# A change to a kernel

A Trainium2 kernel in raw Bass. Each change is traced through the code before it is run; then its result is given, and at the end why.

## The inputs

From the reference program:

~~~python
D_MODEL = 1024
BATCH = 1
SEQ = 1024
DEPTH = 1
CHUNK = 64
Q_BLOCK = 128
SGU_CHUNK = 128
HEAD_DIM = 64
D_ATTN = D_MODEL // 2
N_ATTN_HEADS = D_ATTN // HEAD_DIM
D_SGU = D_MODEL // 2
SGU_GROUP_DIM = 64
N_SGU_GROUPS = D_SGU // SGU_GROUP_DIM
D_MIX = D_ATTN + D_SGU
D_IN = 3 * D_ATTN + N_ATTN_HEADS + 2 * D_SGU
D_FF = -(-8 * D_MODEL // (3 * 256)) * 256
EPS = 1e-6
D_MIX_2 = D_MODEL
SC_WIDTH = D_MIX_2 // 4
SC_GROUPS = 4
SC_KERNEL = 3
GDN_WIDTH = D_MIX_2 // 2
GDN_HEADS = 4
GDN_HEAD_DIM = GDN_WIDTH // GDN_HEADS
GDN_CONV = 4
GDN_CHUNK = 64
SB_WIDTH = D_MIX_2 - SC_WIDTH - GDN_WIDTH
SB_HEADS = 4
SB_HEAD_DIM = SB_WIDTH // SB_HEADS
SB_BLOCK = 128
D_FF_2 = 256 * ((8 * D_MODEL // 3 + 255) // 256)
FFN_CONV = 3
NORM_EPS = 1e-6
SPLIT_SIZES = (SC_WIDTH, SC_WIDTH, SC_WIDTH,
               GDN_WIDTH, GDN_WIDTH, GDN_WIDTH, GDN_WIDTH, GDN_HEADS, GDN_HEADS,
               SB_WIDTH, SB_WIDTH, SB_WIDTH)
_drawn_inputs = setup_inputs
def setup_inputs(seed=0):
    out = dict(first_inputs(seed))
    for name, value in second_inputs(seed + 1).items():
        if name != "x":
            out[name + "_2"] = value
    return out
def setup_inputs(seed=0):
    import zlib
    import numpy as np
    out = dict(_drawn_inputs(seed))
    spreads = {}
    factors = {'sgu_ln_g': 3.972,
     'sgu_ln_b': 8.0,
     'w_gdn_norm_2': 8.0,
     'w_norm_ffn_2': 4.312,
     'w_norm_final_2': 2.784}
    for name, (base, spread) in spreads.items():
        noise = np.random.default_rng([zlib.crc32(name.encode()), seed]).standard_normal(out[name].shape)
        drawn = base * np.exp(spread * noise) if base else spread * noise
        out[name] = __import__('jax').numpy.asarray(drawn.astype(out[name].dtype))
    for name, factor in factors.items():
        out[name] = (out[name] * factor).astype(out[name].dtype)
    return out
~~~

## The kernel

This version passes the check below. Parts that the changes do not touch are left out, as marked.

~~~python
from contextlib import ExitStack
import concourse.bass as bass
from concourse import mybir
ALU = mybir.AluOpType
ACT = mybir.ActivationFunctionType
AX = mybir.AxisListType.X
F32 = mybir.dt.float32
F32R = mybir.dt.float32r
BF16 = mybir.dt.bfloat16
P = 128
S = 1024
D = 1024
NT = S // P
KD = D // P
HALF = 512
NB = 8
EPS = 1e-6
NEG = -1e30
KB = 1024
BASE = 17 * KB
RING = 4
# ... lines 22 to 24 left out
LN_EXP = "natural_log_exp_and_others"
# ... lines 26 to 29 left out
def setup(nc, ctx, a):
    m = Machine()
    m.nc, m.ctx, m.a = nc, ctx, a
    m.at = lambda name, shape, off, dt=F32: nc.alloc_sbuf_tensor_at(name, shape, dt, offset=BASE + int(off * KB))
    m.psum = [ctx.enter_context(nc.psum_tensor(f"bank{b}", [P, HALF], F32)) for b in range(NB)]
    m.ident_b = nc.alloc_sbuf_tensor_at("ident_bf16", [P, P], BF16, offset=BASE + 211200)
    m.later_b = nc.alloc_sbuf_tensor_at("later_keys", [P, P], BF16, offset=BASE + 211456)
    m.xt_hi = m.at("xt_hi", [P, KD, S], 32, F32R)
    m.xt_lo = m.at("xt_lo", [P, KD, S], 64, F32R)
    m.w_raw = m.at("w_raw", [P, RING, HALF], 96)
    m.w_hi = m.at("w_hi", [P, RING, HALF], 104, F32R)
    m.w_lo = m.at("w_lo", [P, RING, HALF], 112, F32R)
    m.ident = m.at("ident", [P, P], 200)
    m.sel = m.at("sel", [8, 8, P], 201)
    m.cols = m.at("cols", [P, 240], 205)
    m.zero = m.at("zero", [P, 1], 206)
    m.eps = m.at("eps", [P, 1], 206.0625)
    m.loaded = [ctx.enter_context(nc.semaphore(f"slice_loaded{u}")) for u in range(RING)]
    m.hi_done = ctx.enter_context(nc.semaphore("slice_hi_done"))
# ... lines 49 to 65 stand in the diff
    return m
ROW = {"mix_norm_g": 0, "out_norm_g": 8, "ffn_norm_g": 16, "w_norm_mix_2": 24, "w_norm_ffn_2": 32,
       "b_s": 40, "w_sconv_2": 48, "w_gdn_conv_2": 54, "w_gdn_norm_2": 102}
ROWS1 = 103
COL_FFC = ROWS1
def load_slices(m, sp, base, first, count, source):
    with sp.Fori(1 if first == 0 else 0, count // RING) as j:
        for u in range(RING):
            sp.wait_ge(m.split, base + first + RING * j + u + 1 - RING)
            dst, src = source(j, u)
            sp.dma_start(dst, src).then_inc(m.loaded[u], 16)
def load_first(m, sp, base, source):
    for u in range(RING):
        if base:
            sp.wait_ge(m.split, base + u + 1 - RING)
        dst, src = source(u)
        sp.dma_start(dst, src).then_inc(m.loaded[u], 16)
def split_slices(m, pool, base, count, start=0):
    r0 = base // RING
    with pool.Fori(start // RING, count // RING) as j:
        for u in range(RING):
            split_slice(m, pool, base + RING * j + u, r0 + j, u, False)
def split_slice(m, pool, n, r, u, fresh):
    zeros = m.zero[:, 0:1].to_broadcast([P, HALF])
    if not fresh:
        pool.wait_ge(m.used, n + 1 - RING)
    pool.wait_ge(m.loaded[u], 16 * r + 16)
    pool.tensor_tensor(m.w_hi[:, u, :], m.w_raw[:, u, :], zeros, ALU.add).then_inc(m.hi_done, 1)
    pool.wait_ge(m.hi_done, n + 1)
    pool.tensor_tensor(m.w_lo[:, u, :], m.w_raw[:, u, :], m.w_hi[:, u, :].bitcast(F32),
                       ALU.subtract).then_inc(m.split, 1)
def split_first(m, pool, base):
    for u in range(RING):
        split_slice(m, pool, base + u, base // RING, u, base == 0)
def columns_of(m, w, col):
    return lambda u: (m.w_raw[:, u, :], w[u * P:(u + 1) * P, col:col + HALF])
def in_turn(m, eng, name):
    sem = m.dve_step if name == "dve" else m.act_step
    def step(ins):
        if name == "dve":
            m.dve_steps += 1
            n = m.dve_steps
        else:
            m.act_steps += 1
            n = m.act_steps
        ins.then_inc(sem, 1)
        eng.wait_ge(sem, n)
    return step
def chunk_products(m, pe, base, chunk, token_major, wait_bank=None):
    for k in range(KD):
        u = k % RING
        pe.wait_ge(m.split, base + k + 1)
        for b in range(NB):
            if k == 0 and wait_bank is not None:
                wait_bank(b)
            if token_major:
                col, tok = slice(0, HALF), slice(b * P, (b + 1) * P)
                pairs = [(m.xt_hi, m.w_hi), (m.xt_hi, m.w_lo), (m.xt_lo, m.w_hi)]
                pairs = [(x[:, k, tok], w[:, u, col]) for x, w in pairs]
            else:
                h, n = b // 4, b % 4
                col, tok = slice(n * P, (n + 1) * P), slice(h * HALF, (h + 1) * HALF)
                pairs = [(m.w_hi, m.xt_hi), (m.w_hi, m.xt_lo), (m.w_lo, m.xt_hi)]
                pairs = [(w[:, u, col], x[:, k, tok]) for w, x in pairs]
            for i, (lhs, rhs) in enumerate(pairs):
                mm = pe.matmul(m.psum[b][:, :], lhs, rhs, start=k == 0 and i == 0, stop=k == KD - 1 and i == 2)
            if b == NB - 1:
                mm.then_inc(m.used, 1)
            elif k == KD - 1:
                mm.then_inc(m.bank_done, 1)
def wait_chunk_bank(m, eng, base, chunk, b):
    if b == NB - 1:
# ... lines 138 to 367 stand in the diff
            act.activation(ln_r[:, :], ln_r[:, :], ACT.Exp, scale=-0.5).then_inc(lnr, 1)
# ... lines 369 to 377 stand in the diff
            for t in range(NT):
                dve.wait_ge(evac, 8 + t + 1)
                step(dve.bn_stats(stats[:, t, :], zv[:, t, :]))
                dve.bn_aggr(mv[:, t, :], stats[:, t, :]).then_inc(stat_done, 1)
            dve.wait_ge(lnr, 1)
            for t in range(NT):
                step(dve.tensor_scalar(zv[:, t, :], zv[:, t, :], mv[:, t, 0:1], ln_r[:, t:t + 1],
                                       ALU.subtract, ALU.mult))
                step(dve.tensor_tensor(zv[:, t, :], zv[:, t, :], lng[:, :], ALU.mult))
# ... lines 387 to 393 stand in the diff
    m.slices += 40
    m.chunks += 5
def mix1_stage(m, zu, zv, v, q, k_, sums_dram, w_sT, first):
    nc = m.nc
    cb = [m.at(f"gate_rows{i}", [P, 2, S], (20, 8)[i]) for i in range(2)]
    sc = m.at("scores", [P, 3, 2, S], 96)
    pt = [[m.at(f"probs_t_low{a}", [P, 4, HALF], 136 + 8 * a) for a in range(2)],
          [m.at(f"probs_t_high{a}", [P, 8, HALF], (48, 80)[a]) for a in range(2)]]
# ... lines 402 to 404 left out
    ls, rl, m0, mx = (m.at(n, [P, 64], 6 + i / 4) for i, n in enumerate(("sums", "inv_sums", "min0", "row_min")))
    ss, ra, ones = m.at("mix_ss", [P, 2, NT], 7), m.at("mix_rstd", [P, 2, NT], 200.75), m.at("ones_col", [P, 2], 7.25)
    junk = m.at("sgu_squares", [P, HALF], 18)
# ... lines 408 to 418 left out
    def width(u, c):
# ... lines 420 to 426 left out
    qk, scored, expd, turned = m.sem("qk"), m.sem("scored"), m.sem("probs"), m.sem("probs_turned")
    pta, ptd, pv, inv = m.sem("probs_t_act"), m.sem("probs_t_dve"), m.sem("pv"), m.sem("inv_done")
    rows, rows_in, attn_out = m.sem("inv_spread"), m.sem("inv_rows_in"), m.sem("attn_out")
# ... lines 430 to 433 left out
    with nc.Block() as block:
        @block.sync
        def _(sp):
            for hp in range(4):
                for a in range(2):
                    if hp >= 2:
                        sp.wait_ge(scored, at_piece[(8 * (hp - 2) + 7, 1, 1)] + 1)
                    sp.dma_start(cb[hp % 2][:, a, :], sums_dram[2 * hp + a:2 * hp + a + 1, :].to_broadcast([P, S]))\
                      .then_inc(in_cb[hp % 2], 16)
            sp.wait_ge(turned, NG)
            load_first(m, sp, m.slices, first)
        @block.tensor
        def _(pe):
# ... lines 447 to 464 left out
            def turn(u):
                hp, i = units[u]
                for a in range(2):
                    pe.wait_ge(expd, 2 * u + a + 1)
                    for g in range(1 + i // 4):
                        n = at_group[(u, a, g)]
                        if n >= 2:
                            if groups[n - 2][2] == 0:
                                pe.wait_ge(pta, copied(n - 2, "act"))
                            else:
                                pe.wait_ge(ptd, copied(n - 2, "dve"))
                        else:
                            pe.wait_ge(sgu_out, 8)
                        for j in range(4 * g, min(i + 1, 4 * g + 4)):
                            mm = pe.transpose(m.psum[4 + n % 2][:, (j % 4) * P:(j % 4 + 1) * P],
                                              sc[:, u % 3, a, j * P:(j + 1) * P], m.ident[:, :])
                        mm.then_inc(turned, 1)
            def values(hh):
                hp, high = hh // 2, 1 - hh % 2
# ... lines 484 to 543 left out
        def _(dve):
# ... lines 545 to 550 left out
            def score(u):
# ... lines 552 to 557 left out
                for c in banks_of(u):
                    c0, c1 = width(u, c)
                    for a in range(2):
# ... lines 561 to 563 left out
                        low = -10 * NEG
                        if c0:
                            dve.wait_ge(scored, n - 1)
                            low = m0[:, 2 * u + a:2 * u + a + 1]
# ... lines 568 to 623 left out
        def _(act):
            def exps(u):
                hp, i = units[u]
                n = (i + 1) * P
                for a in range(2):
                    act.wait_ge(scored, at_piece[(u, a, banks_of(u)[-1])] + 1)
                    act.activation(sc[:, u % 3, a, 0:n], sc[:, u % 3, a, 0:n], ACT.Exp, scale=-1.0,
                                   bias=mx[:, 2 * u + a:2 * u + a + 1],
                                   accum_out=ls[:, 2 * u + a:2 * u + a + 1]).then_inc(expd, 1)
            def copies(u):
                hp, i = units[u]
                high = 1 if i >= 4 else 0
# ... lines 636 to 649 left out
            def high(hh):
                hp, half = hh // 2, 1 - hh % 2
                act.wait_ge(attn_out, hh + 1)
                act.activation(m.xt_hi[:, hp, half * HALF:(half + 1) * HALF], attn[:, hh % 2, :], ACT.Identity,
                               scale=m.cols[:, go + hp:go + hp + 1]).then_inc(a_hi, 1)
# ... lines 655 to 691 left out
        def _(pool):
            for hh in range(8):
                hp, half = hh // 2, 1 - hh % 2
                tok = slice(half * HALF, (half + 1) * HALF)
                pool.wait_ge(attn_out, hh + 1)
                if hh:
                    pool.wait_ge(a_sq, hh)
                pool.tensor_tensor(sq[:, :], attn[:, hh % 2, :], m.cols[:, go + hp:go + hp + 1].to_broadcast([P, HALF]),
                                   ALU.mult).then_inc(a_prod, 1)
                pool.wait_ge(a_prod, hh + 1)
                pool.wait_ge(a_hi, hh + 1)
                pool.tensor_tensor(m.xt_lo[:, hp, tok], sq[:, :], m.xt_hi[:, hp, tok].bitcast(F32),
                                   ALU.subtract).then_inc(a_lo, 1)
                if hp:
                    pool.wait_ge(a_lo, hh + 1)
                    pool.tensor_tensor(sq[:, :], attn[:, hh % 2, :], attn[:, hh % 2, :], ALU.mult).then_inc(sq_one, 1)
                    pool.wait_ge(sq_one, hh - 1)
                    pool.tensor_tensor(sq_acc[:, tok], sq_acc[:, tok], sq[:, :], ALU.add).then_inc(a_sq, 1)
                else:
                    pool.tensor_tensor(sq_acc[:, tok], attn[:, hh % 2, :], attn[:, hh % 2, :], ALU.mult).then_inc(a_sq, 1)
            split_first(m, pool, m.slices)
# ... lines 713 to 715 left out
def mlp_stage(m, tag, w_out, scales, load_x, gcol, w_up, w_down, x_sb, conv, gain, store, next_gcol=None, first=None):
    nc = m.nc
    base, c0 = m.slices, m.chunks
# ... lines 719 to 723 left out
    PAD = 2
    big_hi, big_lo = m.at("big_hi" + tag, [P, 12, HALF], 0, F32R), m.at("big_lo" + tag, [P, 12, HALF], 152, F32R)
    scaled = m.at("scaled" + tag, [P, 4, D], 184)
# ... lines 727 to 732 left out
    junk = m.at("mlp_squares" + tag, [P, 4, D], 176)
    g = m.at("gain" + tag, [P, D], 192.0625)
    ss, rs = m.at("mlp_ss" + tag, [P, 3, NT], 200.5), m.at("mlp_rstd" + tag, [P, 3, NT], 200.625)
    up_v = w_up.rearrange("k (s n) -> k s n", s=2)
    evac, in_x = m.sem("proj_evac" + tag), m.sem("proj_x" + tag)
    filled = m.sem("proj_filled" + tag)
    sq, logd, rdone = m.sem("mlp_square" + tag), m.sem("mlp_log" + tag), m.sem("mlp_rstd_done" + tag)
    scl, turned, t_hi, t_lo = (m.sem(n + tag) for n in ("mlp_scaled", "mlp_turned", "mlp_hi", "mlp_lo"))
# ... lines 741 to 1060 left out
            def low(n, bank, gc):
                h, k = (n // KD) % 2, n % KD
                tok = slice(h * HALF, (h + 1) * HALF)
                dve.wait_ge(t_hi, n + 1)
                dve.scalar_tensor_tensor(m.xt_lo[:, k, tok], m.psum[bank][:, :], m.cols[:, gc + k:gc + k + 1],
                                         m.xt_hi[:, k, tok].bitcast(F32), ALU.mult, ALU.subtract).then_inc(t_lo, 1)
# ... lines 1067 to 1222 left out
HG = 4
def proj2_stage(m, sc, qkv, gz, sqk, sv, gates):
    nc, a = m.nc, m.a
    base, c0 = m.slices, m.chunks
# ... lines 1227 to 1232 left out
    bias_in, rows, turned, cleared = m.sem("gate_bias_in"), m.sem("gate_rows"), m.sem("gate_cols"), m.sem("gate_bias_zero")
    in_small, evac, f_split, f_done, f_evac = (m.sem(n) for n in ("in_ab", "p2_evac", "ab_split", "ab_done", "ab_evac"))
# ... lines 1235 to 1250 left out
        def _(sp):
            sp.dma_start(wf[:, :, :], w[:, 2816:2824].rearrange("(k p) n -> p k n", p=P)).then_inc(in_small, 16)
            sp.wait_ge(cleared, 1)
            sp.dma_start(col8[0:4, 0:1], a["gdn_dt_bias_2"].rearrange("a h -> h a")).then_inc(bias_in, 16)
            sp.dma_start(col8[0:4, 1:2], a["gdn_a_log_2"].rearrange("a h -> h a")).then_inc(bias_in, 16)
            for c in range(NC):
                col = pieces[c][0][0]
                if len(pieces[c]) == 1:
                    load_slices(m, sp, base, 8 * c, 8, lambda j, u: (
                        m.w_raw[:, u, :], w[bass.ds((j * RING + u) * P, P), col:col + HALF]))
                else:
                    apart = pieces[c][1][0] - col
                    before = apart - 256
                    load_slices(m, sp, base, 8 * c, 8, lambda j, u: (
                        m.w_raw[:, u, :].rearrange("p (s n) -> p s n", s=2),
                        w[bass.ds((j * RING + u) * P, P), col - before:col - before + 2 * apart]
                        .rearrange("p (s n) -> p s n", s=2)[:, :, before:apart]))
            sp.wait_ge(in_small, 16)
            sp.wait_ge(bias_in, 32)
        @block.gpsimd
        def _(pool):
            pool.memset(col8[:, :], 0.0).then_inc(cleared, 1)
            pool.wait_ge(in_small, 16)
            pool.tensor_tensor(wf_hi[:, :, :], wf[:, :, :], m.zero[:, 0:1].unsqueeze(2).to_broadcast([P, KD, 8]),
                               ALU.add).then_inc(f_split, 1)
            pool.wait_ge(f_split, 1)
            pool.tensor_tensor(wf_lo[:, :, :], wf[:, :, :], wf_hi[:, :, :].bitcast(F32), ALU.subtract).then_inc(f_split, 1)
            split_slices(m, pool, base, 8 * NC, RING)
# ... lines 1279 to 1405 left out
SBD = 64
# ... lines 1407 to 1419 left out
    at = m.at
# ... lines 1421 to 1430 left out
    made = m.sem("delta_masks")
# ... lines 1432 to 1795 left out
def read_stage(m, q_, k_, v_, t_at, gz, sc, sqk, sv, first):
# ... lines 1797 to 1800 left out
    junk = m.at("delta_squares", [P, P], 194)
    ss, rs = m.at("delta_ss", [P, NT, HG], 200.5), m.at("delta_rs", [P, NT, HG], 200.75)
    svt = m.at("sv_t", [P, NT, 4, SBD], 186)
    tri, allm, keep, mneg = (m.at(n, [P, P], 184 + i / 2) for i, n in enumerate(("tri", "minus_ones", "keep", "not_before")))
    zc, sp, acc, A = (m.at(n, [P, 4, HALF], 120 + 8 * i) for i, n in enumerate(("z_capped", "softplus", "later", "weights")))
    gn = ROW["w_gdn_norm_2"]
    pe_s, dve_s, act_s = m.sem("scan_pe"), m.sem("scan_dve"), m.sem("scan_out")
    zero_state, rs_done, scaled, gated = (m.sem(n) for n in ("scan_state_zero", "scan_rs", "gate_scaled", "gate_done"))
    sc_hi, g_turn, g_hi, g_lo = (m.sem(f"gather_{n}") for n in ("conv_hi", "turned", "hi", "lo"))
    made, turned, values_in = m.sem("sb_made"), m.sem("sb_t"), m.sem("sb_values")
# ... lines 1811 to 1823 left out
    with nc.Block() as block:
        @block.sync
        def _(sp_):
            load_first(m, sp_, m.slices, first)
        @block.gpsimd
        def _(pool):
# ... lines 1830 to 1838 left out
            pool.affine_select(out=mneg[:, :], in_=mneg[:, :], compare_op=ALU.is_gt, fill=NEG, base=0,
                               pattern=[[1, P]], channel_multiplier=-1).then_inc(made, 1)
# ... lines 1841 to 1937 left out
        def _(dve):
# ... lines 1939 to 1952 left out
            for n in range(2):
                dve.wait_ge(turned, n + 1)
                for c in range(2):
                    ins = dve.tensor_copy(svt[:, 4 * c:4 * c + 4, 2 * n:2 * n + 2, :],
# ... lines 1957 to 1968 left out
            def softplus(p):
                for u, h, bank, g, b in units(p):
                    c0 = cols(g, b)
                    dve.wait_ge(logged, u + 1)
                    ins = dve.tensor_tensor(sp[:, h, c0:HALF], sp[:, h, c0:HALF], m.psum[bank][:, c0:HALF], ALU.max)
# ... lines 1974 to 1994 left out
            def output_low(p):
                g, b, q = steps[p]
                if b == 0:
                    tok = slice(g * HALF, (g + 1) * HALF)
                    dve.wait_ge(y_hi, 2 * g + q + 1)
                    dve.tensor_tensor(m.xt_lo[:, 6 + q, tok], m.psum[6 + q][:, :], m.xt_hi[:, 6 + q, tok].bitcast(F32),
                                      ALU.subtract).then_inc(y_lo, 1)
            def gate_low(i):
# ... lines 2003 to 2005 left out
                dve.scalar_tensor_tensor(m.xt_lo[:, 2 + k, tok], m.psum[turn_bank(i)][:, :], m.cols[:, gn:gn + 1],
                                         m.xt_hi[:, 2 + k, tok].bitcast(F32), ALU.mult, ALU.subtract).then_inc(g_lo, 1)
# ... lines 2008 to 2025 left out
        def _(act):
            act.preload_act_table_set(LN_EXP)
            for c in range(NT):
                for h in range(HG):
# ... lines 2030 to 2034 left out
                    act.activation(junk[:, :], m.psum[4 + h][:, 0:P], ACT.Square, accum_out=ss[:, c, h:h + 1]).then_inc(act_s, 1)
            act.wait_ge(act_s, 4 * NT)
            act.activation(rs[:, :, :], ss[:, :, :], ACT.Ln, scale=1.0 / P, bias=m.eps[:, 0:1]).then_inc(rs_done, 1)
            act.wait_ge(rs_done, 1)
            act.activation(rs[:, :, :], rs[:, :, :], ACT.Exp, scale=-0.5).then_inc(rs_done, 1)
            for k in range(2):
                act.activation(m.xt_hi[:, k, :], sc[:, k, :], ACT.Copy).then_inc(sc_hi, 1)
            def logs(p):
                for u, h, bank, g, b in units(p):
                    c0 = cols(g, b)
                    act.wait_ge(capped, u + 1)
                    act.activation(zc[:, h, c0:HALF], zc[:, h, c0:HALF], ACT.Exp).then_inc(exped, 1)
                for u, h, bank, g, b in units(p):
# ... lines 2048 to 2051 left out
                    act.activation(sp[:, h, c0:HALF], zc[:, h, c0:HALF], ACT.Ln, bias=1.0).then_inc(logged, 1)
            def weights(p):
                for u, h, bank, g, b in units(p):
# ... lines 2055 to 2058 left out
                    act.activation(A[:, h, c0:HALF], m.psum[bank][:, c0:HALF], ACT.Exp).then_inc(weighed, 1)
            def output_high(p):
                g, b, q = steps[p]
                if b == 0:
                    act.wait_ge(added, 2 * p + 2)
                    act.activation(m.xt_hi[:, 6 + q, g * HALF:(g + 1) * HALF], m.psum[6 + q][:, :], ACT.Copy).then_inc(y_hi, 1)
            def gate_high(i):
                h, k = i // 4, i % 4
                act.wait_ge(g_turn, i + 1)
                act.activation(m.xt_hi[:, 2 + k, h * HALF:(h + 1) * HALF], m.psum[turn_bank(i)][:, :], ACT.Identity,
                               scale=m.cols[:, gn:gn + 1]).then_inc(g_hi, 1)
# ... lines 2070 to 2079 left out
                    output_high(p - 1)
            output_high(L - 1)
            for i in range(4, 8):
                gate_high(i)
def by_tile(ap):
    return ap.rearrange("(t p) n -> p t n", p=P)
def whole(tile):
    return lambda t, c0, c1: tile[:, t, c0:c1]
# ... lines 2088 to 2105 stand in the diff
              False, a["final_norm_g"], x_dram, ROW["w_norm_mix_2"], columns_of(m, a["w_mix_in_2"][0], 0))
    sc = m.at("sc", [P, 6, S], 0)
    qkv = m.at("qkv", [P, 12, S], 120)
    gz = m.at("gz", [P, NT, 512], 168)
    sqk, sv = m.at("sqk", [P, 4, S], 8), m.at("sv", [P, 2, S], 24)
    gates = {"ab": m.at("ab", [8, S], 192), "gc": m.at("gc", [8, S], 196), "q_sq": m.at("q_sq", [P, S], 184),
             "k_sq": m.at("k_sq", [P, S], 188), "gct": m.at("gct", [P, NT, 8], 200.5), "gbt": m.at("gbt", [P, NT, 8], 200.75),
             "beta": m.at("beta", [P, NT, 4], 206.125), "col8": m.at("col8", [8, 4], 206.03125)}
# ... lines 2114 to 2143 left out
~~~

## The check

Each version is built for the chip and then run in the instruction-level simulator with its race detector on. The run must end, and the outputs must be finite and agree with the reference within bounds. A version can fail by a data race, a semaphore race, a deadlock, NaN or inf, wrong values, a read of memory that it has not written, or a refusal by the build. The simulator fills memory that was never written with NaN and refuses most reads of bytes that still belong to an earlier tile. The race detector takes semaphore waits and drains, with what follows from them, as order. Queue order serves between TensorE's matmuls and transposes, except in the row-tile case below; on another engine it does not order a compute instruction's write after an earlier compute instruction's read, whatever the distance. It also counts as data races, when nothing orders them, two engines on one PSUM bank and 32-partition quadrant, reads included; two matmuls from different row tiles of one tiling mode into one bank and quadrant; and two Pool instructions in which different Q7 cores both read or both write the same 16 partitions, the cores being counted from each operand's start partition. A wait on an engine's compute instruction covers its earlier compute instructions. Most reads of SBUF or PSUM bytes last written under another tensor's name are refused, padding included.

## Change 1, to the kernel above

~~~diff
--- before.py
+++ after.py
@@ -49,17 +49,9 @@
     m.split = ctx.enter_context(nc.semaphore("slice_split"))
     m.used = ctx.enter_context(nc.semaphore("slice_used"))
     m.slices = 0
-    m.norms = m.turns = 0
     m.sem = lambda name: ctx.enter_context(nc.semaphore(name))
     m.bank_done = m.sem("bank_done")
     m.chunks = 0
-    m.norm_square_a, m.norm_square_d = m.sem("norm_square_act"), m.sem("norm_square_dve")
-    m.squares = {"act": 0, "dve": 0}
-    m.norm_rstd = m.sem("norm_rstd")
-    m.norm_scaled = m.sem("norm_scaled")
-    m.norm_turned = m.sem("norm_turned")
-    m.norm_hi = m.sem("norm_hi")
-    m.norm_lo = m.sem("norm_lo")
     m.dve_step = m.sem("dve_step")
     m.act_step = m.sem("act_step")
     m.dve_steps = m.act_steps = 0
@@ -138,230 +130,215 @@
         eng.wait_ge(m.used, base + KD)
     else:
         eng.wait_ge(m.bank_done, (NB - 1) * chunk + b + 1)
-def square_sums(m, eng, name, src, halves, ss, junk, tiles):
-    width = D // halves
-    for t in tiles:
-        for g in range(halves):
-            x, out, acc = src(t, g * width, (g + 1) * width), junk[:, g * width:(g + 1) * width], ss[:, g * NT + t:g * NT + t + 1]
-            sem = m.norm_square_a if name == "act" else m.norm_square_d
-            n = m.squares[name]
-            if n:
-                eng.wait_ge(sem, n)
-            if name == "act":
-                ins = eng.activation(out, x, ACT.Square, accum_out=acc)
-            else:
-                ins = eng.tensor_tensor_reduce(out, x, x, 1.0, 0.0, ALU.mult, ALU.add, acc)
-            ins.then_inc(sem, 1)
-            m.squares[name] += 1
-def inverse_rms(m, act, halves, ss, rstd, half, squares_d):
-    act.wait_ge(m.norm_square_a, m.squares["act"])
-    act.wait_ge(m.norm_square_d, squares_d)
-    step = in_turn(m, act, "act")
-    pick = lambda t: t[:, 0:halves * NT].rearrange("p (g t) -> p g t", t=NT)[:, :, 4 * half:4 * half + 4]
-    step(act.activation(pick(rstd), pick(ss), ACT.Ln, scale=halves / D, bias=m.eps[:, 0:1]))
-    act.activation(pick(rstd), pick(rstd), ACT.Exp, scale=-0.5).then_inc(m.norm_rstd, 1)
-def norm_tiles(half, name):
-    return (4 * half, 4 * half + 1) if name == "act" else (4 * half + 2, 4 * half + 3)
-def norm_stage(m, src, dst, halves, gcol, scratch, first=None):
-    nc = m.nc
-    r, turns = m.norms, m.turns
-    ss = m.at(f"ss{r}", [P, 16], scratch + 8)
-    rstd = m.at(f"rstd{r}", [P, 16], scratch + 8.0625)
-    junk_a, junk_d = m.at(f"junk_a{r}", [P, D], scratch), m.at(f"junk_d{r}", [P, D], scratch + 4)
-    sq_d = m.squares["dve"]
-    with nc.Block() as block:
-        if first is not None:
-            @block.sync
-            def _(sp):
-                load_first(m, sp, m.slices, first)
-            @block.gpsimd
-            def _(pool):
-                split_first(m, pool, m.slices)
-        @block.scalar
-        def _(act):
-            act.preload_act_table_set(LN_EXP)
-            for half in range(2):
-                square_sums(m, act, "act", src, halves, ss, junk_a, norm_tiles(half, "act"))
-                inverse_rms(m, act, halves, ss, rstd, half, sq_d + 2 * halves * (half + 1))
-            for i in range(2 * KD):
-                h, k = i // KD, i % KD
-                act.wait_ge(m.norm_turned, 16 * turns + i + 1)
-                act.activation(m.xt_hi[:, k, h * HALF:(h + 1) * HALF], m.psum[i % NB][:, :], ACT.Identity,
-                               scale=m.cols[:, gcol + k:gcol + k + 1]).then_inc(m.norm_hi, 1)
-        @block.vector
-        def _(dve):
-            for half in range(2):
-                square_sums(m, dve, "dve", src, halves, ss, junk_d, norm_tiles(half, "dve"))
-            width = D // halves
-            for t in range(NT):
-                if t % 4 == 0:
-                    dve.wait_ge(m.norm_rstd, 2 * r + t // 4 + 1)
-                for g in range(halves):
-                    ins = dve.tensor_scalar(dst(t, g * width, (g + 1) * width), src(t, g * width, (g + 1) * width),
-                                            rstd[:, g * NT + t:g * NT + t + 1], None, ALU.mult)
-                ins.then_inc(m.norm_scaled, 1)
-            for i in range(2 * KD):
-                h, k = i // KD, i % KD
-                dve.wait_ge(m.norm_hi, 16 * turns + i + 1)
-                tok = slice(h * HALF, (h + 1) * HALF)
-                dve.scalar_tensor_tensor(m.xt_lo[:, k, tok], m.psum[i % NB][:, :],
-                                         m.cols[:, gcol + k:gcol + k + 1], m.xt_hi[:, k, tok].bitcast(F32),
-                                         ALU.mult, ALU.subtract).then_inc(m.norm_lo, 1)
-        @block.tensor
-        def _(pe):
-            for i in range(2 * KD):
-                h, k = i // KD, i % KD
-                if k == 0:
-                    pe.wait_ge(m.norm_scaled, NT * turns + 4 * (h + 1))
-                if i >= NB:
-                    pe.wait_ge(m.norm_lo, 16 * turns + i + 1 - NB)
-                for j in range(4):
-                    mm = pe.transpose(m.psum[i % NB][:, j * P:(j + 1) * P],
-                                      dst(4 * h + j, k * P, (k + 1) * P), m.ident[:, :])
-                mm.then_inc(m.norm_turned, 1)
-    m.norms += 1
-    m.turns += 1
-def start_stage(m, x_sb, w_s_raw, w_sT):
+def first_stage(m, x_sb, zu, zv, v, q, k_, sp_f, csum, sums_dram, w_sT):
     nc, a = m.nc, m.a
-    rows = m.at("vector_rows", [P, 3, P], 176)
-    in_x, in_rows = m.sem("in_x"), m.sem("in_rows")
-    made, masked, turned, cols_done = m.sem("made"), m.sem("masked"), m.sem("vec_turned"), m.sem("cols_done")
-    in_ws = m.sem("in_ws")
-    with nc.Block() as block:
-        @block.sync
-        def _(sp):
-            for t in range(NT):
-                sp.dma_start(x_sb[:, t, :], a["x"][0, t * P:(t + 1) * P, :]).then_inc(in_x, 16)
-            sp.wait_ge(made, 7)
-            for name in ("mix_norm_g", "out_norm_g", "ffn_norm_g", "w_norm_mix_2", "w_norm_ffn_2", "b_s",
-                         "w_sconv_2", "w_gdn_conv_2", "w_gdn_norm_2"):
-                v = a[name]
-                flat = v.rearrange("a b -> (a b)") if len(v.shape) == 2 else v.rearrange("a b c -> (a b c)")
-                n = flat.shape[0] // P
-                sp.dma_start(rows[ROW[name]:ROW[name] + n, 0, :],
-                             flat.rearrange("(r p) -> r p", p=P)).then_inc(in_rows, 16)
-            f = a["w_ffn_conv_2"].rearrange("a b c -> (a b c)").rearrange("(r p) -> r p", p=P)
-            sp.dma_start(rows[0:88, 1, :], f[0:88, :]).then_inc(in_rows, 16)
-            sp.dma_start(rows[0:44, 2, :], f[88:132, :]).then_inc(in_rows, 16)
-            sp.dma_start(w_s_raw[:, :, :], a["w_s"].rearrange("a g i j -> i (a g) j")).then_inc(in_ws, 16)
-            sp.wait_ge(in_x, 16 * NT)
-        @block.gpsimd
-        def _(pool):
-            pool.memset(m.ident[:, :], 0.0).then_inc(made, 1)
-            pool.memset(m.later_b[:, :], 0.0).then_inc(made, 1)
-            pool.memset(m.sel[:, :, :], 0.0).then_inc(made, 1)
-            pool.memset(m.zero[:, :], 0.0).then_inc(made, 1)
-            pool.memset(m.eps[:, :], EPS).then_inc(made, 1)
-            pool.memset(rows[:, :, :], 0.0).then_inc(made, 1)
-            pool.memset(m.cols[:, :], 0.0).then_inc(made, 1)
-            pool.wait_ge(made, 7)
-            pool.affine_select(out=m.ident[:, :], in_=m.ident[:, :], compare_op=ALU.not_equal, fill=1.0,
-                               base=0, pattern=[[-1, P]], channel_multiplier=1).then_inc(masked, 1)
-            pool.affine_select(out=m.later_b[:, :], in_=m.later_b[:, :], compare_op=ALU.is_ge, fill=-NEG,
-                               base=0, pattern=[[-1, P]], channel_multiplier=1).then_inc(masked, 1)
-            pool.affine_select(out=m.sel[:, :, :], in_=m.sel[:, :, :], compare_op=ALU.not_equal, fill=1.0,
-                               base=0, pattern=[[-1, 8], [0, P]], channel_multiplier=1).then_inc(masked, 1)
-            pool.wait_ge(masked, 3)
-        @block.tensor
-        def _(pe):
-            pe.wait_ge(masked, 3)
-            pe.wait_ge(in_rows, 16 * 11)
-            for j in range(3):
-                mm = pe.transpose(m.psum[0][:, j * P:(j + 1) * P], rows[:, j, :], m.ident[:, :])
-            mm.then_inc(turned, 1)
-            pe.wait_ge(in_ws, 16)
-            for g in range(8):
-                mm = pe.transpose(m.psum[1 + g // 4][:, (g % 4) * P:(g % 4 + 1) * P], w_s_raw[:, g, :], m.ident[:, :])
-            mm.then_inc(turned, 1)
-        @block.vector
-        def _(dve):
-            dve.wait_ge(turned, 1)
-            dve.wait_ge(made, 7)
-            dve.tensor_copy(m.ident_b[:, :], m.ident[:, :])
-            dve.tensor_copy(m.cols[:, 0:ROWS1], m.psum[0][:, 0:ROWS1]).then_inc(cols_done, 1)
-            dve.tensor_copy(m.cols[:, COL_FFC:COL_FFC + 88], m.psum[0][:, P:P + 88]).then_inc(cols_done, 1)
-            dve.tensor_copy(m.cols[:, COL_FFC + 88:COL_FFC + 132], m.psum[0][:, 2 * P:2 * P + 44]).then_inc(cols_done, 1)
-            dve.wait_ge(turned, 2)
-            for c in range(2):
-                dve.tensor_copy(w_sT[:, 4 * c:4 * c + 4, :],
-                                m.psum[1 + c][:, :].rearrange("p (g i) -> p g i", g=4)).then_inc(cols_done, 1)
-            dve.wait_ge(cols_done, 5)
-            dve.memset(w_sT[64:P, :, 0:64], 0.0).then_inc(cols_done, 1)
-            dve.wait_ge(cols_done, 6)
-def proj1_stage(m, zu, zv, v, q, k_, sp_f, csum, sums_dram):
-    nc, a = m.nc, m.a
-    base, c0 = m.slices, m.chunks
     w = a["w_in"][0]
+    gcol = ROW["mix_norm_g"]
+    rows, w_s_raw = m.at("vector_rows", [P, 3, P], 28), m.at("w_s_raw", [P, 8, P], 4)
+    scaled = m.at("x_scaled", [P, NT, D], 152)
+    junk_a, junk_d = m.at("junk_a", [P, D], 4), m.at("junk_d", [P, D], 8)
+    ss, rs = m.at("x_ss", [P, NT], 14), m.at("x_rstd", [P, NT], 14.0625)
+    big_hi, big_lo = m.at("first_hi", [P, 4, HALF], 184, F32R), m.at("first_lo", [P, 4, HALF], 192, F32R)
     lng, lnb = m.at("ln_g", [P, 512], 0), m.at("ln_b", [P, 512], 2)
     wf = m.at("w_f", [P, KD, 8], 12)
     wf_hi, wf_lo = m.at("w_f_hi", [P, KD, 8], 12.25, F32R), m.at("w_f_lo", [P, KD, 8], 12.5, F32R)
     bf = m.at("b_f_col", [8, 1], 12.75)
     stats, mv, ln_r = m.at("ln_stats", [P, NT, 6], 13), m.at("ln_mv", [P, NT, 2], 13.25), m.at("ln_rstd", [P, NT], 13.5)
-    in_small, evac, f_split, f_done = m.sem("in_small"), m.sem("p1_evac"), m.sem("f_split"), m.sem("f_done")
+    in_x = [m.sem(f"in_x{j}") for j in range(4)]
+    in_rows, in_ws, in_small = m.sem("in_rows"), m.sem("in_ws"), m.sem("in_small")
+    made, masked, vec_turned, cols_done = m.sem("made"), m.sem("masked"), m.sem("vec_turned"), m.sem("cols_done")
+    sq_d, rdone, scl = (m.sem(n) for n in ("x_square_dve", "x_rstd_done", "x_scaled_done"))
+    turned, t_hi, t_lo = m.sem("x_turned"), m.sem("x_hi"), m.sem("x_lo")
+    evac, f_split, f_done, f_evac = m.sem("p1_evac"), m.sem("f_split"), m.sem("f_done"), m.sem("f_evac")
     summed, sums_out = m.sem("gates_summed"), m.sem("gate_sums_out")
-    sp_done, lnr, stat_done, f_evac = m.sem("softplus_done"), m.sem("ln_rstd_done"), m.sem("ln_stat"), m.sem("f_evac")
+    lnr, stat_done = m.sem("ln_rstd_done"), m.sem("ln_stat")
     cols = [1544, 1544 + 512, 1024, 0, 512]
+    VECTORS = ("mix_norm_g", "out_norm_g", "ffn_norm_g", "w_norm_mix_2", "w_norm_ffn_2", "b_s", "w_sconv_2",
+               "w_gdn_conv_2", "w_gdn_norm_2")
+    def slice_of(k):
+        if k < RING:
+            return m.w_hi[:, k, :], m.w_lo[:, k, :]
+        return big_hi[:, k - RING, :], big_lo[:, k - RING, :]
     with nc.Block() as block:
         @block.sync
         def _(sp):
+            def load_x(j):
+                sp.dma_start(x_sb[:, 2 * j:2 * j + 2, :], by_tile(a["x"][0, 2 * j * P:(2 * j + 2) * P, :])).then_inc(in_x[j], 16)
+            def load_w(k):
+                if k >= RING:
+                    sp.wait_ge(m.split, k + 1 - RING)
+                sp.dma_start(m.w_raw[:, k % RING, :], w[k * P:(k + 1) * P, cols[0]:cols[0] + HALF]).then_inc(m.loaded[k % RING], 16)
+            load_x(0)
+            load_x(1)
+            load_w(0)
+            load_w(1)
+            load_x(2)
+            load_w(2)
+            load_x(3)
+            load_w(3)
             sp.dma_start(wf[:, :, :], w[:, 1536:1544].rearrange("(k p) n -> p k n", p=P)).then_inc(in_small, 16)
             sp.dma_start(bf[:, :], a["b_f"].rearrange("a h -> h a")).then_inc(in_small, 16)
             sp.dma_start(lng[:, :], a["sgu_ln_g"].to_broadcast([P, 512])).then_inc(in_small, 16)
             sp.dma_start(lnb[:, :], a["sgu_ln_b"].to_broadcast([P, 512])).then_inc(in_small, 16)
-            for c, col in enumerate(cols):
-                load_slices(m, sp, base, 8 * c, 8, lambda j, u: (
-                    m.w_raw[:, u, :], w[bass.ds((j * RING + u) * P, P), col:col + HALF]))
-                if c == 0:
+            for k in range(RING, KD):
+                load_w(k)
+            sp.wait_ge(rdone, 4)
+            sp.dma_start(w_s_raw[:, :, :], a["w_s"].rearrange("a g i j -> i (a g) j")).then_inc(in_ws, 16)
+            for c in range(1, 5):
+                load_slices(m, sp, 0, 8 * c, 8, lambda j, u: (
+                    m.w_raw[:, u, :], w[bass.ds((j * RING + u) * P, P), cols[c]:cols[c] + HALF]))
+                if c == 1:
                     sp.wait_ge(summed, 1)
                     sp.dma_start(sums_dram, csum[:, :]).then_inc(sums_out, 16)
             sp.wait_ge(in_small, 64)
             sp.wait_ge(sums_out, 16)
         @block.gpsimd
         def _(pool):
+            pool.memset(rows[:, :, :], 0.0).then_inc(made, 1)
+            pool.memset(m.ident[:, :], 0.0).then_inc(made, 1)
+            pool.wait_ge(made, 2)
+            pool.affine_select(out=m.ident[:, :], in_=m.ident[:, :], compare_op=ALU.not_equal, fill=1.0,
+                               base=0, pattern=[[-1, P]], channel_multiplier=1).then_inc(masked, 1)
+            pool.memset(m.zero[:, :], 0.0).then_inc(made, 1)
+            pool.memset(m.eps[:, :], EPS).then_inc(made, 1)
+            pool.memset(m.cols[:, :], 0.0).then_inc(made, 1)
+            pool.memset(m.later_b[:, :], 0.0).then_inc(made, 1)
+            pool.memset(m.sel[:, :, :], 0.0).then_inc(made, 1)
+            pool.wait_ge(made, 7)
+            pool.affine_select(out=m.later_b[:, :], in_=m.later_b[:, :], compare_op=ALU.is_ge, fill=-NEG,
+                               base=0, pattern=[[-1, P]], channel_multiplier=1).then_inc(masked, 1)
+            pool.affine_select(out=m.sel[:, :, :], in_=m.sel[:, :, :], compare_op=ALU.not_equal, fill=1.0,
+                               base=0, pattern=[[-1, 8], [0, P]], channel_multiplier=1).then_inc(masked, 1)
+            pool.wait_ge(masked, 3)
+            zeros = m.zero[:, 0:1].to_broadcast([P, HALF])
+            for k in range(KD):
+                u, (hi, lo) = k % RING, slice_of(k)
+                pool.wait_ge(m.loaded[u], 16 * (k // RING) + 16)
+                pool.tensor_tensor(hi, m.w_raw[:, u, :], zeros, ALU.add).then_inc(m.hi_done, 1)
+                pool.wait_ge(m.hi_done, k + 1)
+                pool.tensor_tensor(lo, m.w_raw[:, u, :], hi.bitcast(F32), ALU.subtract).then_inc(m.split, 1)
             pool.wait_ge(in_small, 64)
             pool.tensor_tensor(wf_hi[:, :, :], wf[:, :, :], m.zero[:, 0:1].unsqueeze(2).to_broadcast([P, KD, 8]), ALU.add).then_inc(f_split, 1)
             pool.wait_ge(f_split, 1)
             pool.tensor_tensor(wf_lo[:, :, :], wf[:, :, :], wf_hi[:, :, :].bitcast(F32), ALU.subtract).then_inc(f_split, 1)
-            split_slices(m, pool, base, 40, RING)
+            split_slices(m, pool, 8, 32)
         @block.tensor
         def _(pe):
+            def turn(h, k):
+                n = 8 * h + k
+                pe.wait_ge(scl, 4 * (h + 1))
+                if n >= 4:
+                    pe.wait_ge(t_lo, n - 3)
+                for j in range(4):
+                    mm = pe.transpose(m.psum[4 + n % 4][:, j * P:(j + 1) * P], scaled[:, 4 * h + j, k * P:(k + 1) * P], m.ident[:, :])
+                mm.then_inc(turned, 1)
+            pe.wait_ge(masked, 1)
+            pe.wait_ge(in_rows, 16 * 11)
+            for j in range(3):
+                mm = pe.transpose(m.psum[0][:, j * P:(j + 1) * P], rows[:, j, :], m.ident[:, :])
+            mm.then_inc(vec_turned, 1)
+            for k in range(KD):
+                turn(0, k)
+            pe.wait_ge(cols_done, 3)
+            for h in range(2):
+                for k in range(KD):
+                    hi, lo = slice_of(k)
+                    pe.wait_ge(m.split, k + 1)
+                    pe.wait_ge(t_lo, 8 * h + k + 1)
+                    for b in range(4 * h, 4 * h + 4):
+                        if k == 0:
+                            pe.wait_ge(t_lo, 5 + b if h == 0 else 9 + b)
+                        tok = slice(b * P, (b + 1) * P)
+                        pe.matmul(m.psum[b][:, :], m.xt_hi[:, k, tok], hi, start=k == 0, stop=False)
+                        pe.matmul(m.psum[b][:, :], m.xt_hi[:, k, tok], lo, start=False, stop=False)
+                        mm = pe.matmul(m.psum[b][:, :], m.xt_lo[:, k, tok], hi, start=False, stop=k == KD - 1)
+                        if b == NB - 1:
+                            mm.then_inc(m.used, 1)
+                        elif k == KD - 1:
+                            mm.then_inc(m.bank_done, 1)
+                    if h == 0 and 3 <= k < 7:
+                        turn(1, 2 * (k - 3))
+                        turn(1, 2 * (k - 3) + 1)
             pe.wait_ge(f_split, 2)
             for h in range(2):
                 tok = slice(h * HALF, (h + 1) * HALF)
+                pe.wait_ge(evac, h + 1)
                 for k in range(KD):
                     pe.matmul(m.psum[h][0:8, :], wf_hi[:, k, :], m.xt_hi[:, k, tok], start=k == 0, stop=False)
                     pe.matmul(m.psum[h][0:8, :], wf_hi[:, k, :], m.xt_lo[:, k, tok], start=False, stop=False)
                     mm = pe.matmul(m.psum[h][0:8, :], wf_lo[:, k, :], m.xt_hi[:, k, tok], start=False, stop=k == KD - 1)
                 mm.then_inc(f_done, 1)
-            for c in range(5):
+            pe.wait_ge(in_ws, 16)
+            for g in range(8):
+                if g % 4 == 0:
+                    pe.wait_ge(evac, 2 + g // 4 + 1)
+                mm = pe.transpose(m.psum[2 + g // 4][:, (g % 4) * P:(g % 4 + 1) * P], w_s_raw[:, g, :], m.ident[:, :])
+            mm.then_inc(vec_turned, 1)
+            for c in range(1, 5):
                 def wait_bank(b):
-                    if c == 0 and b < 2:
+                    pe.wait_ge(evac, 8 * (c - 1) + b + 1)
+                    if c == 1 and b < 2:
                         pe.wait_ge(f_evac, b + 1)
-                    if c >= 1:
-                        pe.wait_ge(evac, 8 * (c - 1) + b + 1)
-                chunk_products(m, pe, base + 8 * c, c0 + c, c < 3, wait_bank)
+                    elif c == 1 and b < 4:
+                        pe.wait_ge(cols_done, 3 + b - 1)
+                chunk_products(m, pe, 8 * c, c, c < 3, wait_bank)
         @block.scalar
         def _(act):
+            act.wait_ge(made, 1)
+            for name in VECTORS:
+                vec = a[name]
+                flat = vec.rearrange("a b -> (a b)") if len(vec.shape) == 2 else vec.rearrange("a b c -> (a b c)")
+                n = flat.shape[0] // P
+                act.dma_start(rows[ROW[name]:ROW[name] + n, 0, :], flat.rearrange("(r p) -> r p", p=P)).then_inc(in_rows, 16)
+            f = a["w_ffn_conv_2"].rearrange("a b c -> (a b c)").rearrange("(r p) -> r p", p=P)
+            act.dma_start(rows[0:88, 1, :], f[0:88, :]).then_inc(in_rows, 16)
+            act.dma_start(rows[0:44, 2, :], f[88:132, :]).then_inc(in_rows, 16)
             act.preload_act_table_set(LN_EXP)
+            step = in_turn(m, act, "act")
+            def square_pair(j):
+                act.wait_ge(in_x[j], 16)
+                step(act.activation(junk_a[:, :], x_sb[:, 2 * j, :], ACT.Square, accum_out=ss[:, 2 * j:2 * j + 1]))
+                act.wait_ge(sq_d, j + 1)
+                act.wait_ge(made, 4)
+                step(act.activation(rs[:, 2 * j:2 * j + 2], ss[:, 2 * j:2 * j + 2], ACT.Ln, scale=1.0 / D, bias=m.eps[:, 0:1]))
+                act.activation(rs[:, 2 * j:2 * j + 2], rs[:, 2 * j:2 * j + 2], ACT.Exp, scale=-0.5).then_inc(rdone, 1)
+            def high(h, k):
+                n = 8 * h + k
+                act.wait_ge(turned, n + 1)
+                act.activation(m.xt_hi[:, k, h * HALF:(h + 1) * HALF], m.psum[4 + n % 4][:, :], ACT.Identity,
+                               scale=m.cols[:, gcol + k:gcol + k + 1]).then_inc(t_hi, 1)
+            square_pair(0)
+            square_pair(1)
+            act.wait_ge(cols_done, 3)
+            for k in range(4):
+                high(0, k)
+            square_pair(2)
+            for k in range(4, KD):
+                high(0, k)
+            square_pair(3)
+            for k in range(KD):
+                high(1, k)
+            for b in range(NB):
+                wait_chunk_bank(m, act, 0, 0, b)
+                act.activation(zu[:, b, :], m.psum[b][:, :], ACT.Gelu).then_inc(evac, 1)
             act.wait_ge(in_small, 64)
             for h in range(2):
                 act.wait_ge(f_done, h + 1)
                 act.activation(sp_f[:, 0, h * HALF:(h + 1) * HALF], m.psum[h][0:8, :], ACT.Identity,
                                bias=bf[:, 0:1]).then_inc(f_evac, 1)
             act.wait_ge(f_evac, 2)
-            step = in_turn(m, act, "act")
             step(act.activation(sp_f[:, 1, :], sp_f[:, 0, :], ACT.Abs))
             step(act.activation(sp_f[:, 1, :], sp_f[:, 1, :], ACT.Exp, scale=-1.0))
-            act.activation(sp_f[:, 1, :], sp_f[:, 1, :], ACT.Ln, bias=1.0).then_inc(sp_done, 1)
-            for c in range(3):
+            act.activation(sp_f[:, 1, :], sp_f[:, 1, :], ACT.Ln, bias=1.0).then_inc(f_evac, 1)
+            for c in range(1, 3):
                 if c == 2:
                     act.preload_act_table_set(LN_EXP)
                 for b in range(NB):
-                    wait_chunk_bank(m, act, base + 8 * c, c0 + c, b)
+                    wait_chunk_bank(m, act, 8 * c, c, b)
                     if c == 2:
                         ins = act.activation(v[:, b, :], m.psum[b][:, :], ACT.Copy)
                     else:
-                        ins = act.activation((zu, zv)[c][:, b, :], m.psum[b][:, :], ACT.Gelu)
+                        ins = act.activation(zv[:, b, :], m.psum[b][:, :], ACT.Gelu)
                     ins.then_inc(evac, 1)
             act.wait_ge(stat_done, NT)
             step(act.activation(ln_r[:, :], mv[:, :, 1], ACT.Ln, bias=m.eps[:, 0:1]))
@@ -369,9 +346,52 @@
         @block.vector
         def _(dve):
             step = in_turn(m, dve, "dve")
+            def square(j):
+                dve.wait_ge(in_x[j], 16)
+                if j:
+                    dve.wait_ge(sq_d, j)
+                x = x_sb[:, 2 * j + 1, :]
+                dve.tensor_tensor_reduce(junk_d[:, :], x, x, 1.0, 0.0, ALU.mult, ALU.add, ss[:, 2 * j + 1:2 * j + 2]).then_inc(sq_d, 1)
+            def scale(j):
+                dve.wait_ge(rdone, j + 1)
+                for t in (2 * j, 2 * j + 1):
+                    dve.tensor_scalar(scaled[:, t, :], x_sb[:, t, :], rs[:, t:t + 1], None, ALU.mult).then_inc(scl, 1)
+            def low(h, k):
+                n = 8 * h + k
+                tok = slice(h * HALF, (h + 1) * HALF)
+                dve.wait_ge(t_hi, n + 1)
+                dve.scalar_tensor_tensor(m.xt_lo[:, k, tok], m.psum[4 + n % 4][:, :], m.cols[:, gcol + k:gcol + k + 1],
+                                         m.xt_hi[:, k, tok].bitcast(F32), ALU.mult, ALU.subtract).then_inc(t_lo, 1)
+            for j in range(2):
+                square(j)
+                scale(j)
+            dve.wait_ge(masked, 1)
+            dve.tensor_copy(m.ident_b[:, :], m.ident[:, :])
+            dve.wait_ge(made, 5)
+            dve.wait_ge(vec_turned, 1)
+            dve.tensor_copy(m.cols[:, 0:ROWS1], m.psum[0][:, 0:ROWS1]).then_inc(cols_done, 1)
+            dve.tensor_copy(m.cols[:, COL_FFC:COL_FFC + 88], m.psum[0][:, P:P + 88]).then_inc(cols_done, 1)
+            dve.tensor_copy(m.cols[:, COL_FFC + 88:COL_FFC + 132], m.psum[0][:, 2 * P:2 * P + 44]).then_inc(cols_done, 1)
+            dve.wait_ge(cols_done, 3)
+            for k in range(4):
+                low(0, k)
+            square(2)
+            scale(2)
+            for k in range(4, KD):
+                low(0, k)
+            square(3)
+            scale(3)
+            for k in range(KD):
+                low(1, k)
+            dve.wait_ge(vec_turned, 2)
+            for c in range(2):
+                dve.tensor_copy(w_sT[:, 4 * c:4 * c + 4, :],
+                                m.psum[2 + c][:, :].rearrange("p (g i) -> p g i", g=4)).then_inc(cols_done, 1)
+            dve.wait_ge(cols_done, 5)
+            dve.memset(w_sT[64:P, :, 0:64], 0.0).then_inc(cols_done, 1)
             dve.wait_ge(f_evac, 2)
             step(dve.tensor_scalar(sp_f[:, 2, :], sp_f[:, 0, :], -1.0, 0.0, ALU.mult, ALU.max))
-            dve.wait_ge(sp_done, 1)
+            dve.wait_ge(f_evac, 3)
             step(dve.scalar_tensor_tensor(sp_f[:, 1, :], sp_f[:, 1, :], -1.0, sp_f[:, 2, :], ALU.mult, ALU.subtract))
             step(dve.memset(sp_f[:, 2, :], 1.0))
             dve.tensor_tensor_scan(csum[:, :], sp_f[:, 2, :], sp_f[:, 1, :], 0.0, ALU.mult, ALU.add).then_inc(summed, 1)
@@ -387,7 +407,7 @@
                 step(dve.tensor_tensor(zv[:, t, :], zv[:, t, :], lnb[:, :], ALU.add))
             for c in range(2):
                 for b in range(NB):
-                    wait_chunk_bank(m, dve, base + 8 * (3 + c), c0 + 3 + c, b)
+                    wait_chunk_bank(m, dve, 8 * (3 + c), 3 + c, b)
                     h, n = b // 4, b % 4
                     dve.tensor_scalar((q, k_)[c][:, n, h * HALF:(h + 1) * HALF], m.psum[b][:, :],
                                       (-(DH ** -0.5), 1.0)[c], None, ALU.mult).then_inc(evac, 1)
@@ -2088,18 +2108,13 @@
 def program(m, out):
     a = m.a
     x_sb = m.at("x_sb", [P, NT, D], 120)
-    w_s_raw = m.at("w_s_raw", [P, 8, P], 184)
     w_sT = m.at("w_sT", [P, 8, P], 16)
-    start_stage(m, x_sb, w_s_raw, w_sT)
-    spare1 = m.at("x_scaled", [P, NT, D], 152)
-    norm_stage(m, whole(x_sb), whole(spare1), 1, ROW["mix_norm_g"], 6,
-               columns_of(m, a["w_in"][0], 1544))
     zu, zv = m.at("zu", [P, NT, 512], 120), m.at("zv", [P, NT, 512], 136)
     v = m.at("v", [P, NT, 512], 152)
     q, k_ = m.at("q", [P, 4, S], 168), m.at("k", [P, 4, S], 184)
     sp_f, csum = m.at("sp_f", [8, 3, S], 20), m.at("csum", [8, S], 4)
     sums_dram = m.nc.dram_tensor("gate_sums", [8, S], F32, kind="Internal").ap()
-    proj1_stage(m, zu, zv, v, q, k_, sp_f, csum, sums_dram)
+    first_stage(m, x_sb, zu, zv, v, q, k_, sp_f, csum, sums_dram, w_sT)
     scales = mix1_stage(m, zu, zv, v, q, k_, sums_dram, w_sT, paired_first(m, a["w_out"][0]))
     x_dram = m.nc.dram_tensor("x_between", [S, D], F32, kind="Internal").ap()
     mlp_stage(m, "", a["w_out"][0], scales, a["x"][0], ROW["ffn_norm_g"], a["w_gate_up"][0], a["w_down"][0], x_sb,
~~~

### Trace

1. Hunks in order.
 - Setup: the `norm_*` semaphores, `m.squares`, `m.norms` and `m.turns` go.
 - `square_sums`, `inverse_rms`, `norm_stage`, `start_stage` and `proj1_stage` become one block, `first_stage`. Slices 4 to 7 of chunk 0 go to `big_hi`/`big_lo` (184, 192 KiB), `rows` moves to 28, `w_s_raw` to 4, and `ss`/`rs` sit at 14. Chunk 0 runs in two token halves, with banks 4-7 turning x. `x` loads in four pairs.
 - Vector hunk: squares, scales, low parts, column copies and `w_sT` copies move in, and `sp_done` becomes `f_evac` 3.
 - Evacuation hunk: base is 0 and chunk numbers are absolute.
 - `program`: calls `first_stage`.

2. Do any waits deadlock at the start? Sync issues all four x loads and w 0-3 before its first wait. Act `square_pair(0)` waits `in_x[0]` and `sq_d` 1. DVE `square(0)` gives `sq_d` 1, then `scale(0)` waits `rdone` 1, which act supplies. The second pair runs alike, so `scl` is 4. PE waits `masked` 1 and `in_rows` 176 (nine vectors plus two DMAs is 11), transposes rows into bank 0, and gives `vec_turned` 1. DVE copies bank 0 to `cols`, so `cols_done` is 3, which act awaits. No cycle.

3. Are constants ready? The `made` order is rows 1, ident 2, zero 3, eps 4, cols 5, later_b 6, sel 7. Act's row DMAs wait 1, Ln with `m.eps` waits 4, and DVE's `cols` write waits 5. Pool's `zeros` follows its wait for 7. The ident select follows `made` 2, and PE and DVE both wait `masked` 1. Each count names the right producer.

4. Turning banks: `turn` uses bank 4+n%4 and waits `t_lo` n-3. n=4 waits 1 (low of n=0, bank 4). n=8 waits 5 (low of n=4). n=15 waits 12 (low of n=11, bank 7). DVE's low follows `t_hi`, so act's read of the bank is covered too. Act reads bank n only after `turned` n+1, and DVE after `t_hi` n+1, so two readers never share a bank.

5. Can the interleave stall? After k=3 in half 0, PE asks `scl` 8 for n=8. Act at that time does high 4-7, then `square_pair(3)`. DVE does low 4-7, `square(3)`, `scale(3)`. These need `turned` 8, and all eight half-0 turns were issued before the products. n=12 waits `t_lo` 9, from low(1,0), which needs `turned` 9 only. It proceeds.

6. Chunk 0 products. Half 0 writes banks 0-3 after `cols_done` 3, which closes DVE's read of bank 0. Half 1, k=0: bank 4 waits `t_lo` 13 (n=12 was the last in bank 4) and bank 7 waits 16 (n=15). Operands wait `t_lo` 8h+k+1, so 1 at first, 12 at h=1,k=3, 16 last. Starts occur at k==0 for each bank. By the Trainium skill's PSUM page the clear covers that bank only, so transposes into banks 4-7 do not disturb open groups in 0-3.

7. Counts: `bank_done` rises for b=0..3 in half 0 and b=4..6 in half 1, making 7. `used` rises once per k at b=7, making 8. Act's `wait_chunk_bank` for chunk 0 asks 1..7, then `used` 8. Chunk 1 asks `bank_done` 8 onward. These agree.

8. Weight ring. Load k=4 waits `split` 1. Slice 8 waits `split` 5, which is slice 4, the previous tenant of `w_raw[0]`. `split_slices(m, pool, 8, 32)` has r0=2 and asks `loaded[0]` 48, the third load. `w_hi[0]` last served slice 0 in half 1, and slice 8 waits `used` 5, past k=0 of half 1. Slice 11 waits 8. `hi_done` n+1 = 9 follows eight earlier increments. The last slice 39 waits `used` 36. Closed by those counts.

9. Does Sync's `summed` wait inside c==1 hang? Loads 8-15 need `split` at most 12, that is `used` 8, from chunk 0. `summed` needs `vec_turned` 2 and `f_evac` 3. PE reaches those after chunk 0: `f_split` 2 comes from pool before `split_slices`, `evac` 1 and 2 from act's zu, and `in_ws` from Sync after `rdone` 4, ahead of the c loop. No cycle.

10. Reuse of banks 0-3 afterwards. The gate product in bank h waits `evac` h+1. The `w_s_raw` transposes wait `evac` 3 and 4 for banks 2 and 3. Chunk 1 waits `f_evac` 1 and 2 for banks 0 and 1, and `cols_done` 4 and 5 for banks 2 and 3. Each is the reader's own increment.

11. Memory overlays.
 - `zu` (120-136) overwrites x tiles 0-3: act has waited `turned` 16, which follows `scl` 8, so DVE's reads are done, and act's squares were stepped.
 - `v` and `q` overwrite `x_scaled` after all transposes.
 - `k` overwrites the big slices in chunk 4.
 - `w_s_raw` (4-8) over `junk_a`: the DMA waits `rdone` 4, after the last square.
 - `csum` (4-8) over `w_s_raw`: DVE waited `vec_turned` 2.
 - `sp_f[:,2,:]` is 28-32 KiB over `rows`: rows were read before `vec_turned` 1, and the row is written before it is read.
 - Stats end at 13.1875, mv at 13.3125, `ln_r` at 13.53, and `ss` starts at 14. No clash.

12. Same-engine hazards. `junk_d` rewrites wait `sq_d` j, and `junk_a` is stepped. Ln to Exp on `rs` is stepped. Low parts read `cols` after DVE's own `cols_done` 3. The `w_sT` memset waits 5; its dropped final wait is covered by later DVE steps before the block ends. Abs, Exp and Ln are stepped, and DVE waits `f_evac` 3 before row 1.

13. Act `evac` runs zu 1-8, zv 9-16, v 17-24, with DVE afterwards. `bn_stats` waits 8+t+1, right for zv. Chunk 4, b=0 waits 25, DVE's first `q`. Gelu now precedes the gate's Exp/Ln with no preload between; the skill's ScalarE page says a compiler pass loads tables where needed.

14. Removed names: no printed line outside the deleted functions uses `m.norms`, `m.turns` or `square_sums`; the middle of `mlp_stage` is left out. Semaphores go from 24 to 25, growth of one.

15. The riskiest new access is the half 1 product into banks 4-7 over the turned tiles. It is closed by `pe.wait_ge(t_lo, 5 + b if h == 0 else 9 + b)`. No fault is left standing, so a pass is forecast.

Verdict before the run: it passes the check (chance of passing: 88 in 100).

### Result

The version passed the check. It also gave the right result on a Trainium2 chip.

## Why change 1 passed

A near version failed with a data race:

~~~text
RaceCondition: Single-core race (core 0)
WRITE(sp_f_68) without proper synchronization with prior op READ(w_s_raw_71) which is PE instruction #308, but this WRITE is only synchronized with PE instructions through #307.
Prior Instruction I-853 :  PE Matmult wait:S[p1_evac]>=3 out=[dt.float32@bank2_set:[[512, 128], [1, 128]]] in=[dt.float32@ident_56_set:[[128, 128], [1, 128]], dt.float32@w_s_raw_71_set:[[1024, 128], [1, 128]]] start_tensor_calc=True stop_tensor_calc=True is_transpose=True tile_size=(128, 128) tile_position=(0, 0) 
[cut]
~~~

From that version to this one:

~~~diff
--- before.py
+++ after.py
@@ -135,5 +135,5 @@
     w = a["w_in"][0]
     gcol = ROW["mix_norm_g"]
-    rows, w_s_raw = m.at("vector_rows", [P, 3, P], 28), m.at("w_s_raw", [P, 8, P], 24)
+    rows, w_s_raw = m.at("vector_rows", [P, 3, P], 28), m.at("w_s_raw", [P, 8, P], 4)
     scaled = m.at("x_scaled", [P, NT, D], 152)
     junk_a, junk_d = m.at("junk_a", [P, D], 4), m.at("junk_d", [P, D], 8)
@@ -181,7 +181,8 @@
             sp.dma_start(lng[:, :], a["sgu_ln_g"].to_broadcast([P, 512])).then_inc(in_small, 16)
             sp.dma_start(lnb[:, :], a["sgu_ln_b"].to_broadcast([P, 512])).then_inc(in_small, 16)
-            sp.dma_start(w_s_raw[:, :, :], a["w_s"].rearrange("a g i j -> i (a g) j")).then_inc(in_ws, 16)
             for k in range(RING, KD):
                 load_w(k)
+            sp.wait_ge(rdone, 4)
+            sp.dma_start(w_s_raw[:, :, :], a["w_s"].rearrange("a g i j -> i (a g) j")).then_inc(in_ws, 16)
             for c in range(1, 5):
                 load_slices(m, sp, 0, 8 * c, 8, lambda j, u: (
~~~

The place that could most easily have broken is the reuse of the bytes of `w_s_raw`.

The near version put it at 24. Its size is 8 × 128 × 4 bytes, 4 KiB, so it covered 24 to 28 KiB. `sp_f` starts at 20 with 4 KiB rows, so those bytes are `sp_f[:, 1, :]`. Act first writes them with `ACT.Abs`. Its latest wait on PE is `f_done` 2, and PE issues the `w_s_raw` transposes after that product. The message shows this: the transpose with `p1_evac` >= 3 is PE #308, while the write is ordered only through #307. The writing instruction is cut from the message, so Abs is likely. The message supplies the rule: the write needs a wait that covers the transpose.

At 4, the later tenant is `csum`, written only by the DVE scan. DVE has by then passed `dve.wait_ge(vec_turned, 2)`, raised by the last of the eight transposes. The earlier tenant is `junk_a`. `sp.wait_ge(rdone, 4)` holds the load until act's fourth Exp, which follows the stepped fourth Square. `junk_d`, at 8 to 12 KiB, does not overlap. Moving without that wait would leave the load unordered with the squares (not run).

The trace in hindsight. The forecast was right. Step 11 decided it: it names both tenants of 4 to 8 KiB, `junk_a` closed by `rdone` 4 and `csum` closed by `vec_turned` 2. Step 15 ranks the half 1 bank reuse as riskiest; the near run points at the `w_s_raw` bytes, which step 11 had already closed. Recounted and standing: `t_lo` 13 and 16, `used` 5, 8 and 36, `split` 12, `evac` 25, and semaphores 24 to 25. Step 12 is wrong in one word: Abs and Exp are stepped, but Ln is not; it raises `f_evac` to 3, which DVE waits for, so the conclusion holds. Step 5 misplaces high and low 4-7: bank 3 at k=0 already waits `t_lo` 8, so they are over before PE asks `scl` 8; its conclusion also holds. Step 14 rested partly on left-out lines of `mlp_stage`; the pass settles that, and also the doubt about tables after Gelu in step 13, the chip run included.

To carry over. When setup work is merged into a later stage and a scratch tensor shares bytes with others, find the first writer of each later tenant and check that its own engine waits for the scratch tensor's last reader. Then check that the load waits for the earlier tenant's last writer and last reader.
